# Prefetch and placement of the last gate-column weight block, with reordered start-up steps in the input projection

A Trainium2 kernel in raw Bass, reviewed for correctness before it was run.

## The reference

~~~python
import math
import jax, jax.numpy as jnp
from jax import lax
import numpy as np
D_MODEL = 1024
BATCH = 1
SEQ = 512
DEPTH = 2
N_A = DEPTH // 2
N_B = DEPTH - N_A
N_HEADS = 16
HEAD_DIM = D_MODEL // N_HEADS
D_FF = 4 * D_MODEL
CONV_W = 3
Q_BLOCK = 128
N_MOD = 6
EPS = 1e-6
kernel_name = "yoco_shortconv_fox_adaln_trunk"
def rms_norm(x, g):
    xf = x.astype(jnp.float32)
    y = xf * lax.rsqrt(jnp.mean(xf * xf, axis=-1, keepdims=True) + EPS)
    return y.astype(x.dtype) * g
def modulate(h, shift, scale):
    return h * (1 + scale[:, None, :]) + shift[:, None, :]
def short_conv_mixer(h, w_in, conv_w, w_out):
    d = h.shape[-1]
    u = h @ w_in
    b_g, c_g, xv = jnp.split(u, 3, axis=-1)
    z = c_g * xv
    zc = lax.conv_general_dilated(
        z, conv_w[:, None, :],
        window_strides=(1,), padding=[(CONV_W - 1, 0)],
        dimension_numbers=("NWC", "WIO", "NWC"),
        feature_group_count=d)
    return (b_g * zc) @ w_out
def squared_relu_mlp(h, w1, w2):
    a = jax.nn.relu(h @ w1)
    return (a * a) @ w2
def shared_kv(x, kv_norm_g, w_kv, k_norm_g, w_f, b_f):
    b, s, d = x.shape
    h = rms_norm(x, kv_norm_g)
    k, v = jnp.split(h @ w_kv, 2, axis=-1)
    k = rms_norm(k.reshape(b, s, N_HEADS, HEAD_DIM), k_norm_g)
    v = v.reshape(b, s, N_HEADS, HEAD_DIM)
    log_f = jax.nn.log_sigmoid((h @ w_f + b_f).astype(jnp.float32))
    F = jnp.cumsum(log_f, axis=1)
    return k, v, jnp.transpose(F, (0, 2, 1))
def fox_mixer(h, q_w, q_norm_g, o_w, k, v, F):
    b, s, d = h.shape
    nblk = s // Q_BLOCK
    q = rms_norm((h @ q_w).reshape(b, s, N_HEADS, HEAD_DIM), q_norm_g)
    q_blocks = q.reshape(b, nblk, Q_BLOCK, N_HEADS, HEAD_DIM).transpose(1, 0, 2, 3, 4)
    F_blocks = F.reshape(b, N_HEADS, nblk, Q_BLOCK).transpose(2, 0, 1, 3)
    offsets = jnp.arange(nblk, dtype=jnp.int32) * Q_BLOCK
    key_pos = jnp.arange(s, dtype=jnp.int32)
    scale = 1.0 / math.sqrt(HEAD_DIM)
    def one_block(args):
        qb, Fq, off = args
        logits = jnp.einsum("bqhd,bkhd->bhqk", qb, k).astype(jnp.float32) * scale
        logits = logits + (Fq[..., :, None] - F[..., None, :])
        q_pos = off + jnp.arange(Q_BLOCK, dtype=jnp.int32)
        causal = key_pos[None, :] <= q_pos[:, None]
        logits = jnp.where(causal[None, None], logits, -1e30)
        p = jax.nn.softmax(logits, axis=-1)
        return jnp.einsum("bhqk,bkhd->bqhd", p.astype(v.dtype), v)
    out = lax.map(one_block, (q_blocks, F_blocks, offsets))
    out = out.transpose(1, 0, 2, 3, 4).reshape(b, s, d)
    return out @ o_w
def setup_inputs(seed: int = 0) -> dict:
    key = jax.random.key(seed)
    ks = jax.random.split(key, 24)
    D, H, hd, FF = D_MODEL, N_HEADS, HEAD_DIM, D_FF
    nrm = lambda k, shape, s: jax.random.normal(k, shape, jnp.float32) * s
    gain = lambda k, shape: 1.0 + 0.05 * jax.random.normal(k, shape, jnp.float32)
    return {
        "x": nrm(ks[0], (BATCH, SEQ, D), 1.0),
        "c": nrm(ks[1], (BATCH, D), 1.0),
        "ada_w": nrm(ks[2], (DEPTH, D, N_MOD * D), 0.5 * D ** -0.5),
        "ada_b": nrm(ks[3], (DEPTH, N_MOD * D), 0.1),
        "norm_mix_g": gain(ks[4], (DEPTH, D)),
        "norm_mlp_g": gain(ks[5], (DEPTH, D)),
        "sc_w_in": nrm(ks[6], (N_A, D, 3 * D), D ** -0.5),
        "sc_conv": nrm(ks[7], (N_A, CONV_W, D), CONV_W ** -0.5),
        "sc_w_out": nrm(ks[8], (N_A, D, D), D ** -0.5),
        "kv_norm_g": gain(ks[9], (D,)),
        "w_kv": nrm(ks[10], (D, 2 * D), D ** -0.5),
        "k_norm_g": gain(ks[11], (hd,)),
        "w_f": nrm(ks[12], (D, H), 0.5 * D ** -0.5),
        "b_f": jax.random.uniform(ks[13], (H,), jnp.float32, 1.0, 6.0),
        "q_w": nrm(ks[14], (N_B, D, D), D ** -0.5),
        "q_norm_g": gain(ks[15], (N_B, hd)),
        "o_w": nrm(ks[16], (N_B, D, D), D ** -0.5),
        "mlp_w1": nrm(ks[17], (DEPTH, D, FF), D ** -0.5),
        "mlp_w2": nrm(ks[18], (DEPTH, FF, D), FF ** -0.5),
    }
def reference(x, c, ada_w, ada_b, norm_mix_g, norm_mlp_g, sc_w_in, sc_conv, sc_w_out,
              kv_norm_g, w_kv, k_norm_g, w_f, b_f, q_w, q_norm_g, o_w, mlp_w1, mlp_w2):
    c_act = jax.nn.silu(c)
    k = v = F = None
    for l in range(DEPTH):
        mod = c_act @ ada_w[l] + ada_b[l]
        sh_m, sc_m, g_m, sh_f, sc_f, g_f = jnp.split(mod, N_MOD, axis=-1)
        h = modulate(rms_norm(x, norm_mix_g[l]), sh_m, sc_m)
        if l < N_A:
            y = short_conv_mixer(h, sc_w_in[l], sc_conv[l], sc_w_out[l])
        else:
            i = l - N_A
            y = fox_mixer(h, q_w[i], q_norm_g[i], o_w[i], k, v, F)
        x = x + g_m[:, None, :] * y
        h = modulate(rms_norm(x, norm_mlp_g[l]), sh_f, sc_f)
        x = x + g_f[:, None, :] * squared_relu_mlp(h, mlp_w1[l], mlp_w2[l])
        if l == N_A - 1:
            k, v, F = shared_kv(x, kv_norm_g, w_kv, k_norm_g, w_f, b_f)
    return x
_drawn_inputs = setup_inputs
def setup_inputs(seed=0):
    import zlib
    import numpy as np
    out = dict(_drawn_inputs(seed))
    spreads = {}
    factors = {'kv_norm_g': 8.0, 'k_norm_g': 8.0, 'w_f': 8.0, 'q_norm_g': 8.0}
    for name, (base, spread) in spreads.items():
        noise = np.random.default_rng([zlib.crc32(name.encode()), seed]).standard_normal(out[name].shape)
        drawn = base * np.exp(spread * noise) if base else spread * noise
        out[name] = __import__('jax').numpy.asarray(drawn.astype(out[name].dtype))
    for name, factor in factors.items():
        out[name] = (out[name] * factor).astype(out[name].dtype)
    return out
~~~

## The kernel before

This version passed the check below.

Parts that the change does not touch are left out, as marked.

~~~python
from contextlib import ExitStack
import concourse.bass as bass
from concourse import mybir
F32 = mybir.dt.float32
F32R = mybir.dt.float32r
BF16 = mybir.dt.bfloat16
ALU = mybir.AluOpType
ACT = mybir.ActivationFunctionType
AX_X = mybir.AxisListType.X
P = 128
D = 1024
T = 512
KT = D // P
TT = T // P
FF = 4 * D
CH = FF // D
HEADS = 16
HD = D // HEADS
CONV = 3
NMOD = 6
EPS = 1e-6
MASKED = -1e30
WIN = 0
WOUT = WIN + 3 * KT
MLP0 = WOUT + KT
KVQ = MLP0 + 2 * CH * KT
OUT = KVQ + 3 * KT
MLP1 = OUT + KT
UPS = FF // P
PARTS = FF // T
LAST = PARTS - 1
PRODUCTS = [("a11", "b11", 0), ("s2", "t2", 1), ("s1", "t1", 2), ("a12", "b21", 0), ("s3", "t3", 1), ("s4", "b22", 2),
            ("a22", "t4", 1)]
PAIR_OF = {"a11": "p1", "b11": "p1", "s2": "p6", "t2": "p6", "s1": "p5", "t1": "p5", "a2": "p2", "b21": "p2",
           "s3": "p7", "t3": "p7", "s4": "p3", "b22": "p3", "t4": "p4"}
SECOND_HIGH = ("b11", "s2", "s1", "a2", "t3", "s4")
G_SUM_AT = {"s3": 1, "s1": 2, "s2": 3, "s4": 4}
W2_SUM_AT = {"t1": 1, "t2": 2, "t3": 3, "t4": 4}
AFTER = {"p1": 1, "p6": 2, "p5": 3, "p2": 4, "p7": 5, "p3": 6, "p4": 7}
W2_SLOT = {"b11": 0, "t2": 1, "t1": 2, "b21": 3, "t3": 4, "b22": 5, "t4": 6}
W2_GATED = ("b11", "b21", "t3", "b22")
G_SLOT = {"a11": 0, "s1": 1, "a12": 2, "a22": 3}
SUM_SLOT = {"s2": 0, "s3": 1, "s4": 2}
REGION_AFTER_LAST = [0, 1, 4, 5, 2, 3, 6, 7]
LAST_BANKS = [7, 0]
GROUP = 4
UNITS = KT
FIRST_BLOCKS = GROUP + 1
FIRST_BANK = [0, 1, 2, 3, 5]
ADA_SLOTS = 4
X_BANK = [0, 1, 2, 3, 7, 5, 7, 5]
STRIPS = 4
KVQ_ORDER = [("k", 0), ("v", 0), ("k", 1), ("q", 0), ("q", 1), ("v", 1)]
KVQ_ORDER += [(kind, j) for j in range(2, KT) for kind in "kqv"]
BLOCK_OF = {name: KVQ + n for n, name in enumerate(KVQ_ORDER)}
NORM_ORDER = [(kind, j) for j in range(KT) for kind in "kq"]
NORM_OF = {name: n for n, name in enumerate(NORM_ORDER)}
SQUARE_OF = {name: n for n, name in enumerate(name for name in KVQ_ORDER if name[0] != "v")}
KVQ_BANK = {(kind, j): 1 if kind == "k" else (0, 2)[(kind == "v") ^ j % 2] for kind, j in KVQ_ORDER}
KVQ_BANK["k", 1] = 7
MISC = 3
SUM_BANK = {name: MISC for name in KVQ_ORDER}
SUM_BANK["q", 0] = 5
SUM_BANK.update({("q", j): 7 for j in range(2, KT)})
SQUARE_SLOT = {name: 0 if name == ("q", 0) else 1 for name in KVQ_ORDER}
WHOLE_SQUARES = (("q", 0), ("q", 1))
PARTS_OF = {name: n for n, name in enumerate(name for name in NORM_ORDER if name not in WHOLE_SQUARES)}
R_C, R_MIX, R_MLP, R_CONV, R_KV, R_KN, R_QN = 0, 8, 24, 40, 64, 72, 73
ROWS = 74
P_OFF = [P * (qt * (qt + 1) // 2) for qt in range(TT)]
P_COLS = P * TT * (TT + 1) // 2
LOGITS_AT = {0: (4, 0), 1: (4, 2 * P), 2: (5, 0), 3: (6, 0)}
Q_TILES = (3, 2, 1, 0)
PT_AT = {0: 1, 1: 5, 3: 8, 2: 9}
PT_BLOCKS = 11
def yoco_trunk(nc, x_in, c_in, ada_w, ada_b, norm_mix_g, norm_mlp_g, sc_w_in, sc_conv, sc_w_out,
               kv_norm_g, w_kv, k_norm_g, w_f, b_f, q_w, q_norm_g, o_w, mlp_w1, mlp_w2, out):
    top = [-(-nc.sbuf_base // 64) * 64]
    def at(name, shape, dt, offset):
        return nc.alloc_sbuf_tensor_at(name, shape, dt, offset=offset)
    def size(shape, dt):
        n = 2 if dt == BF16 else 4
        for s in shape[1:]:
# ... lines 84 to 153 left out
    mask_b = new("mask_b", [P, P], BF16)
    neg_f = new("neg_f", [96, T], BF16)
    gate_row, = stacked(region_tv, [("gate_row", [P, 2, T], F32)])
    assert top[0] == region_tv + size([P, 2, T], F32)
    ident = new("ident", [P, P], F32)
    ones = new("ones", [P, P], F32)
    v_parts, = stacked(region_vp, [("v_parts", [P, TT, 4, HD], F32R)])
    spare_lo, = stacked(region_vp, [("spare_lo", [P, 1, KT, P], F32R)])
    spare_raw, = stacked(region_vp, [("spare_raw", [P, 1, KT, P], F32)])
    spare_hi, = stacked(region_kv + size([P, KT, T + CONV - 1], F32) + size([P, NMOD * D], F32) + size([P, 2, 2 * D], F32),
                        [("spare_hi", [P, 1, KT, P], F32R)])
    spare = (spare_hi, spare_lo)
    region_rows = region(2 * size([P, P], F32))
    rows_a, rows_b = stacked(region_rows, [("rows_a", [ROWS, P], F32), ("rows_b", [2 * NMOD * KT, P], F32)])
    fold, fold_sum = stacked(region_rows, [("fold", [P, NMOD, KT, STRIPS], F32), ("fold_sum", [P, P // STRIPS], F32)])
    cols = new("cols", [P, ROWS], F32)
    ada_bias = new("ada_bias", [P, 2 * NMOD * KT], F32)
    mod = new("mod", [P, 2 * NMOD * KT], F32)
    gains = new("gains", [P, 4, KT], F32)
    c_act = new("c_act", [P, KT], F32)
    c_tmp = new("c_tmp", [P, KT], F32)
    q_gain = new("q_gain", [P, 1], F32)
    k_gain = new("k_gain", [P, 1], F32)
    eps_col = new("eps_col", [P, 1], F32)
    tok = new("tok", [P, 4, TT], F32)
# ... lines 179 to 214 left out
    with ExitStack() as ctx:
        banks = ctx.enter_context(nc.psum_tensor("bank", [P, 8, T], F32))
        bank = [banks[:, i, :] for i in range(8)]
        def sem(name):
            return ctx.enter_context(nc.semaphore(name))
# ... lines 220 to 334 left out
        HALF = [slice(0, T // 2), slice(T // 2, T)]
        HALF_OUT = [slice(0, T), slice(T, 2 * T)]
        ALL = slice(0, T)
        SPLIT = 3
        SQ = [None] + [n * (KT - 1 + SPLIT - 1) for n in range(3)]
# ... lines 340 to 342 left out
        FOLD_BANK = {ADA_GATE: 4, ADA_MLP: 5, ADA_GATE2: 6, ADA_ALL: 5}
        FOLD_PARTS = {ADA_GATE: (2, 3), ADA_MLP: (3, 5), ADA_GATE2: (5, 6), ADA_ALL: (0, NMOD)}
        FOLDS = {ADA_GATE: 1, ADA_MLP: 3, ADA_GATE2: 4, ADA_ALL: 4 + NMOD}
        M_MLP0, M_MIX1, M_MLP1 = UNITS + 1, UNITS + 2, UNITS + 3
        C_IDENT, C_EPS, C_ONES, C_IDENT_B, C_MASK, C_HEAD, C_NEG_F = 1, 2, 3, 4, 5, 7, 8
        W2_FREED = {"b11": 1, "t2": 2, "t1": 3, "b21": 4, "t3": 5, "b22": 6, "t4": 7}
        KEY_MOVES, QUERY_MOVES, PADS = 2, 2, 6
        OWN = [slice(0, HD), slice(HD, P)]
        @block.sync
        def _(sp):
# ... lines 353 to 389 left out
            sp.dma_start(bf_col[:], b_f.rearrange("(h a) -> h a", a=1)).then_inc(rows_more, 16)
            def ada_pair(s, layer, part, pair):
                rows = bass.ds(pair * 2, 2) if not isinstance(pair, int) else slice(2 * pair, 2 * pair + 2)
                at = bass.ds(part * D, D) if not isinstance(part, int) else slice(part * D, (part + 1) * D)
                sp.dma_start(ada_raw[:, s, :].rearrange("p (a c) -> p a c", a=2),
                             ada_w[layer].rearrange("(k p) n -> p k n", p=P)[:, rows, at]).then_inc(ada_more[s], 16)
            def blocks(first, n, source, ada=None):
                with sp.Fori(0, n // GROUP) as i:
                    for s in range(GROUP):
                        sp.wait_ge(pe_done, 4 * i + (first + s) - 3)
                        load_block(s, source(4 * i + s))
                        if ada and s % 2:
                            layer, part = ada
                            sp.wait_ge(ada_used, 4 * i + (first + s - 1) - 2 + 2 * KT)
                            ada_pair(s // 2, layer, part, 2 * i + s // 2)
            def one_group(first, n0, source, slot_free, ada=None):
                for s in range(GROUP):
                    sp.wait_ge(*slot_free(s))
                    load_block(s, source(n0 + s))
                    if ada and s % 2:
                        layer, part = ada
                        sp.wait_ge(ada_used, first + n0 + s - 1 - 2 + 2 * KT)
                        ada_pair(s // 2, layer, part, n0 // 2 + s // 2)
            def mlp(layer, first):
# ... lines 414 to 430 left out
            def last_mlp():
                up = columns(mlp_w1[1])
                w2 = mlp_w2[1].rearrange("(k p) n -> p k n", p=P)
                def load_up(n):
                    if n < UPS:
                        sp.wait_ge(pe_done, (MLP1 if n >= GROUP else OUT + GROUP) + n - 3)
                        load_block((MLP1 + n) % GROUP, up(n))
                def load_down(name, c, freed):
# ... lines 439 to 445 left out
                for n in range(GROUP):
                    load_up(n)
                sp.wait_ge(pe_done, OUT + 1)
                load_down("b11", 0, None)
                load_down("t3", 0, None)
                load_down("b22", 0, None)
                load_down("b21", 0, None)
                for n in range(GROUP):
                    load_up(GROUP + n)
                for c in range(LAST):
                    n0 = GROUP * (c + 2)
                    load_up(n0)
                    load_down("b11", c + 1, "p1")
                    load_up(n0 + 1)
                    load_down("b21", c + 1, "p2")
                    load_up(n0 + 2)
                    load_down("t3", c + 1, "p7")
                    load_down("b22", c + 1, "p3")
                    load_up(n0 + 3)
            for s in range(1, GROUP):
                sp.wait_ge(*((first_used, s + 1) if s < GROUP - 1 else (pe_done, GROUP)))
                load_block(s, c_g(GROUP + s))
                if s == 1:
                    sp.wait_ge(ms_ok, TT)
                    ada_pair(0, 0, 2, 0)
                if s == 2:
                    ada_pair(1, 0, 2, 1)
            for s in range(2):
                sp.wait_ge(ada_used, 2 * KT + 2 * s + 2)
                ada_pair(s, 0, 2, 2 + s)
            blocks(KT, KT, columns(sc_w_in[0], 2 * D), (0, 3))
            blocks(2 * KT, KT, columns(sc_w_in[0], 0), (0, 4))
            blocks(WOUT, GROUP, columns(sc_w_out[0]), (0, 5))
            for s in range(GROUP):
                sp.wait_ge(pe_done, WOUT + GROUP + s - 3)
                block = columns(sc_w_out[0])(GROUP + s)
                if s == 1:
                    sp.dma_start(spare_raw[:, 0, :, :], block).then_inc(raw_in[s], 16)
                else:
                    load_block(s, block)
                if s % 2:
                    sp.wait_ge(ada_used, WOUT + GROUP + s - 1 - 2 + 2 * KT)
                    ada_pair(s // 2, 0, 5, 2 + s // 2)
            mlp(0, MLP0)
# ... lines 490 to 518 left out
            for (kind, j), b in BLOCK_OF.items():
# ... lines 520 to 528 left out
                if freed and freed[0] == "k" and freed[1] >= 2:
                    rest_of_pair(freed[1] - 1)
                sp.wait_ge(pe_done, b - 3)
                src = q_w[0] if kind == "q" else w_kv
                c0 = j * P + (D if kind == "v" else 0)
# ... lines 534 to 538 left out
            for n in range(KT):
# ... lines 540 to 545 left out
                if n < GROUP:
                    sp.wait_ge(pe_done, OUT + n - 3)
                    load_block(n, o_block(n))
                    continue
                if n == GROUP:
                    rest_of_pair(KT - 1)
                    sp.wait_ge(pe_done, BLOCK_OF["q", KT - 1] + 1)
                sp.dma_start(out_raw[:, n - GROUP, :, :], o_block(n)).then_inc(out_raw_in[n - GROUP], 16)
            last_mlp()
# ... lines 555 to 567 left out
        def _(pool):
# ... lines 569 to 613 left out
            pool.wait_ge(fg_sum, 1)
            pool.wait_ge(lo_ok, BLOCK_OF["q", 1] + 1)
            link(pool.tensor_copy(neg_f[0:HEADS, :], f))
            link(pool.tensor_tensor(fg_u[:], f, neg_f[0:HEADS, :], ALU.subtract))
# ... lines 618 to 622 left out
        def _(pe):
            mm, turn = nc.tensor.matmul, nc.tensor.transpose
            def products(out, weights_hi, weights_lo, hi, lo, k, cols=ALL):
                mm(out[:, cols], weights_hi, hi[:, k, cols], start=(k == 0), stop=False)
                mm(out[:, cols], weights_hi, lo[:, k, cols], start=False, stop=False)
                return mm(out[:, cols], weights_lo, hi[:, k, cols], start=False, stop=(k == KT - 1))
            def part_of(b, s, out, hi, lo, tiles, ready=None, cols=ALL, weights=(w_hi, w_lo)):
                pe.wait_ge(lo_ok, b + 1)
                for k in tiles:
                    if ready:
# ... lines 633 to 635 left out
            def dense(g, jj, hi, lo, ready=None, between=None):
# ... lines 637 to 643 left out
                else:
                    last = part_of(b, s, out, hi, lo, range(KT), ready)
                last.then_inc(pe_done, 1)
            def layer(first, n, hi, lo, ready):
                with pe.Fori(0, n) as i:
                    for jj in range(GROUP):
                        dense(i + first, jj, hi, lo, ready if jj == 0 else None)
            def norm_sum(n, half):
# ... lines 652 to 656 left out
                pe.wait_ge(sq_half, norm_no(n, half))
                mm(out, ones[:], tb[:, 1 - half, cols], start=False, stop=True).then_inc(norm_pe, 1)
            def last_blocks(b, hi, lo, n, weights=(w_hi, w_lo)):
                def part(one, out, tiles, cols):
                    if one == WOUT + 5:
# ... lines 662 to 667 left out
                for one in blocks:
# ... lines 669 to 673 left out
                    else:
                        last = part(one, out, range(KT), HALF[1])
                    last.then_inc(pe_done, 1)
            def first_blocks(base, targets, n, third):
                def step(which, half, k):
# ... lines 679 to 702 left out
            def block_target(b, out):
                return out, lambda k: w_hi[:, b % GROUP, k, :], lambda k: w_lo[:, b % GROUP, k, :], pe_done, (lo_ok, b + 1)
            def ada_sums(n):
                first, last = FOLD_PARTS[n]
                cols_out = slice(0, KT * (last - first))
                pe.wait_ge(ada_folded, FOLDS[n])
                pe.wait_ge(ada_red, n)
                for i in range(STRIPS):
                    strip = mm(bank[FOLD_BANK[n]][32 * i:32 * i + 32, cols_out], fold_sum[:],
                               fold[:, first:last, :, i], start=True, stop=True, skip_group_check=True)
                strip.then_inc(ada_turned, 1)
            zeros = c_wide[:].rearrange("p k a -> p (k a)")
            def keep_busy(n, wide=True):
                for i in range(n):
                    mm(bank[0][:] if wide else bank[0][:, 0:2 * P], ones[:] if wide else zeros[:, 0:P],
                       x_rows[:, 0, 0:T] if wide else zeros, start=True, stop=True, skip_group_check=True)
            pe.wait_ge(wide_zero, 1)
            keep_busy(10, False)
            pe.wait_ge(consts, C_ONES)
            pe.wait_ge(rows_in, 16 * 3)
            turn(bank[7][:, 0:R_MLP], rows_a[0:R_MLP, :], ident[0:R_MLP, 0:R_MLP]).then_inc(cols_pe, 1)
            nb = 2 * NMOD * KT
            turn(bank[6][:, 0:nb], rows_b[:], ident[0:nb, 0:nb]).then_inc(cols_pe, 1)
            def inv_turn():
                pe.wait_ge(inv_ok, 1)
                for t in range(TT):
                    v = turn(bank[4][:, t * P:(t + 1) * P], tok[:, 3, t:t + 1].broadcast_to([P, P]), ident[:])
                v.then_inc(inv_turned, 1)
            def unit_strips(e, halves=(0, 1)):
                if e:
                    pe.wait_ge(ada_red, e)
                for half in halves:
                    pe.wait_ge(ada_in[e % ADA_SLOTS][half], 32 * (e // ADA_SLOTS + 1))
                    for i in range(STRIPS):
# ... lines 737 to 740 left out
                        if half:
                            strip.then_inc(ada_strip, 1)
            def unit_sum(e):
                pe.wait_ge(ada_taken, e + 1)
                for n in range(2):
# ... lines 746 to 749 left out
            def x_turn(j):
                if j == 4:
                    pe.wait_ge(cols_ok, 1)
                if j > 5:
                    pe.wait_ge(x_ok, j - 1)
                for t in range(TT):
                    if j == 0:
# ... lines 757 to 759 left out
            def first_weights(b, k):
# ... lines 761 to 763 left out
                return spare_hi[:, 0, k, :], spare_lo[:, 0, k, :]
            def first_products(k, blocks=range(FIRST_BLOCKS)):
                pe.wait_ge(lo_ok if k % 2 else first_lo_ok, k // 2 + 1)
                pe.wait_ge(hh_ok, H_MIX0 + k + 1)
                for b in blocks:
                    if k == 0:
                        pe.wait_ge(x_ok, b + 1 if b < GROUP else KT)
                    high, low = first_weights(b, k)
                    to = bank[FIRST_BANK[b]]
# ... lines 773 to 776 left out
                    if k == KT - 1:
                        last.then_inc(pe_done, 1)
                if b == FIRST_BLOCKS - 1 and k % 2 and k < KT - 1:
                    last.then_inc(first_used, 1)
            pe.wait_ge(cols_ok, 2)
            for j in range(4):
                x_turn(j)
            pe.wait_ge(c_ok, 2)
            unit_strips(0, (0,))
            x_turn(4)
            unit_strips(0, (1,))
            inv_turn()
            x_turn(5)
            unit_sum(0)
            x_turn(6)
            x_turn(7)
            pe.wait_ge(x_ok, 1)
            keep_busy(1)
            unit_strips(1, (0,))
            first_products(0, range(0, 1))
            unit_strips(1, (1,))
            first_products(0, range(1, 2))
            unit_sum(1)
            first_products(0, range(2, FIRST_BLOCKS))
            for k in range(1, KT - 1):
                unit_strips(k + 1)
                first_products(k, range(0, 1))
                unit_sum(k + 1)
                first_products(k, range(1, FIRST_BLOCKS))
            first_products(KT - 1)
            pe.wait_ge(rows_more, 16 * 8)
            pe.wait_ge(x_ok, KT)
            turn(bank[7][:, 0:ROWS], rows_a[:], ident[0:ROWS, 0:ROWS]).then_inc(cols_pe, 1)
            for jj in range(FIRST_BLOCKS - GROUP, GROUP):
                dense(1, jj, h_hi, h_lo)
            layer(2, 3 * KT // GROUP - 2, h_hi, h_lo, None)
            ada_sums(ADA_GATE)
            for jj in range(GROUP):
                dense(WOUT // GROUP, jj, g_hi, g_lo, (lambda k: pe.wait_ge(g_ok, G_CONV + k + 1)) if jj == 0 else None)
            ada_sums(ADA_MLP)
            for jj in range(GROUP - SPLIT):
                dense(WOUT // GROUP + 1, jj, g_hi, g_lo)
            pe.wait_ge(ada_red, ADA_GATE2)
            last_blocks(WOUT + KT - 1, g_hi, g_lo, 1)
            def open_mlp(first, h_base, n):
                pe.wait_ge(bank_free, first - 3)
                first_blocks(h_base, [block_target(first + i, bank[i]) for i in range(2)], n, (first + 2, bank[2]))
                part_of(first + 2, 2, bank[2], h_hi, h_lo, range(KT), cols=HALF[1]).then_inc(pe_done, 1)
            def mlp(first, h_base, g_base, n):
                def up(c):
# ... lines 827 to 845 left out
            def up_block(n):
                b = MLP1 + n
                pe.wait_ge(bank_free, MLP1 if n < GROUP + 2 else b - 1)
                part_of(b, b % GROUP, bank[6 + n % 2], h_hi, h_lo, range(KT)).then_inc(pe_done, 1)
            def three(out, g_cols, left, right, c, k, start, cols=ALL):
                g_high, g_low = (g_operand(left, c, low)[:, k, g_cols] for low in (False, True))
# ... lines 852 to 941 left out
            EARLY, LATE = range(0, KT // 2), range(KT // 2, KT)
# ... lines 943 to 1122 left out
        def _(act):
# ... lines 1124 to 1129 left out
            def split(g, jj, beside=0):
                g, jj = g + jj // GROUP, jj % GROUP
                act.wait_ge(raw_in[jj], 16 * g + (16 - 16 * beside))
                go(w_hi[:, jj, :, :], raw[:, jj, :, :], ACT.Copy).then_inc(hi_ok, 1)
            def split_spare():
                act.wait_ge(raw_in[1], 16 * (WOUT // GROUP + 1) + 16)
                go(spare_hi[:, 0, :, :], spare_raw[:, 0, :, :], ACT.Copy).then_inc(hi_ok, 1)
            def split_out(s):
                act.wait_ge(out_raw_in[s], 16)
                go(out_hi[:, s, :, :], out_raw[:, s, :, :], ACT.Copy).then_inc(hi_ok, 1)
            def groups(first, n, step, written_out=False):
                if written_out:
                    for j in range(n * GROUP):
# ... lines 1143 to 1157 left out
            def h_tile(m, j, hi, shift, cols=ALL):
                act.wait_ge(hs_ok, m + 1)
                if shift is None:
                    go(hi[:, j, cols], hs_slot(j, cols), ACT.Copy).then_inc(hh_ok, 1)
                else:
                    go(hi[:, j, cols], hs_slot(j, cols), ACT.Identity, bias=shift).then_inc(hh_ok, 1)
            def kv_tile(m, j, cols):
                act.wait_ge(hs_ok, m + 1)
                go(h_hi[:, j, cols], rms_tile(j, cols), ACT.Copy, scale=kv_gain(j)).then_inc(hh_ok, 1)
            def half_square(n, half, i, b):
                j = KT - SPLIT + i
# ... lines 1169 to 1198 left out
            def token_square(t):
                act.wait_ge(x_loaded[t], 16)
                go(x_sq[:, t, :], x_rows[:, t, :], ACT.Square, accum_out=tok[:, 0, t:t + 1]).then_inc(ms_ok, 1)
            def x_tile(j):
                act.wait_ge(x_turned, j + 1)
                go(x[:, j, :], bank[X_BANK[j]][:], ACT.Copy).then_inc(x_ok, 1)
            for t in range(TT):
                token_square(t)
# ... lines 1207 to 1209 left out
            act.wait_ge(consts, C_EPS)
            act.wait_ge(ms_ok, TT)
            link(go(tok[:, 1, :], tok[:, 0, :], ACT.Ln, bias=eps_col[:], scale=1.0 / D))
            go(tok[:, 1, :], tok[:, 1, :], ACT.Exp, scale=-0.5).then_inc(norm_y, 1)
            for j in range(5):
                x_tile(j)
            def split_first(k):
                act.wait_ge(raw_in[k // 2] if k % 2 else first_in[k // 2], 16)
                go(first_hi[:, k, :], first_raw[:, k, :], ACT.Copy).then_inc(hi_ok if k % 2 else first_hi_ok,
                                                                             2 if k == KT - 1 else 1)
                if k % 2 == 0:
                    act.wait_ge(*((spare_in[k // 2], 16) if k // 2 < KT // 2 - 1 else (raw_in[0], 32)))
                    go(spare_hi[:, 0, k:k + 2, :], spare_raw[:, 0, k:k + 2, :], ACT.Copy).then_inc(spare_hi_ok, 1)
            def first_tile(j):
                h_tile(H_MIX0 + j, j, h_hi, mcol(0, 0, j))
            split_first(0)
            x_tile(5)
            x_tile(6)
            first_tile(0)
            x_tile(7)
            for k in range(1, KT):
                split_first(k)
                first_tile(k)
            split(1, 1)
            def step_cg(g, jj, j):
                act.wait_ge(pe_done, 4 * g + jj + 1)
                of = bank[FIRST_BANK[j] if j < FIRST_BLOCKS else jj]
                go(z[:, bass.ds(j, 1), CONV - 1:] if not isinstance(j, int) else z[:, j:j + 1, CONV - 1:],
                   of.rearrange("p (a t) -> p a t", a=1), ACT.Copy).then_inc(bank_free, 1)
                if j >= 3:
                    split(g, jj + 3)
            def step_xv(g, jj, j):
                split(g, jj + 3)
            def step_bg(g, jj, j):
                act.wait_ge(bank_free, 4 * g + jj - 1)
                z_t = z[:, bass.ds(j, 1), CONV - 1:] if not isinstance(j, int) else z[:, j:j + 1, CONV - 1:]
                go(ta[:, jj % 2, :].rearrange("p (a t) -> p a t", a=1), z_t, ACT.Copy,
                   scale=col(cols, j + (R_CONV + 2 * KT))).then_inc(conv0, 1)
                act.wait_ge(bank_free, 4 * g + jj + 1)
                go(tile3(g_hi, j), tb[:, jj % 2, :], ACT.Copy).then_inc(g_hi_ok, 1)
                split(g, jj + 3)
            groups(WIN // GROUP, 2, step_cg, True)
# ... lines 1252 to 1262 left out
            def into_stream(first, n):
# ... lines 1264 to 1280 left out
                if n == 2:
                    act.wait_ge(wf_loaded, 16)
                    act.wait_ge(wf_zero, 2)
                    go(wf_hi[:, :, 0:HEADS], wf_raw[:], ACT.Copy).then_inc(wf_hi_ok, 1)
            into_stream(WOUT, 1)
            act.wait_ge(mod_ok, M_MLP0)
            norm_in_halves(1, WOUT + KT - 1, lambda m, j, cols: h_tile(H_MLP0 + m, j, h_hi, mcol(0, 3, j), cols))
            def mlp(first, g_base):
                def step_up(c):
                    def step(g, jj, j):
                        act.wait_ge(pe_done, 4 * g + jj + 1)
                        act.wait_ge(bank_free, 4 * g + jj)
                        act.wait_ge(g_ok, KT * c + j + (g_base - 1))
# ... lines 1294 to 1308 left out
            def last_mlp():
# ... lines 1310 to 1312 left out
                def squares(n):
                    b, c, high, k = MLP1 + n, n // GROUP, n // 2 % 2, n % 2
                    act.wait_ge(pe_done, b + 1)
                    act.wait_ge(bank_free, b)
                    if c >= 2:
# ... lines 1318 to 1323 left out
                def high_g(name, c):
# ... lines 1325 to 1333 left out
                    if name in SUM_SLOT:
                        if c:
                            act.wait_ge(product_done, 7 * (c - 1) + {"s2": 2, "s3": 5, "s4": 6}[name])
                        go(gs_hi[:, SUM_SLOT[name], :, :], gs_raw[:, SUM_SLOT[name], :, :],
                           ACT.Copy).then_inc(pair_hi_ok[PAIR_OF[name]], 1)
                    else:
                        go(ga_hi[c % 2][:, slots, :, :], ga_raw[c % 2][:, slots, :, :],
                           ACT.Copy).then_inc(pair_hi_ok[PAIR_OF[name]], 1)
                def high_w(name, c):
                    if c == LAST:
# ... lines 1344 to 1565 left out
        def _(dve):
# ... lines 1567 to 1609 left out
            def h_low(m, j, shift, hi, lo, cols=ALL):
                dve.wait_ge(hh_ok, m + 1)
                if shift is None:
                    tt(lo[:, j, cols], hs_slot(j, cols), hi[:, j, cols], ALU.subtract).then_inc(h_ok, 1)
                else:
                    stt(out=lo[:, j, cols], in0=hs_slot(j, cols), scalar=shift(j), in1=hi[:, j, cols],
                        op0=ALU.add, op1=ALU.subtract).then_inc(h_ok, 1)
            def times_rms(m, j, part):
                tt(rms_tile(j, part), x[:, j, part], rms[:, part], ALU.mult).then_inc(hs_ok, 1)
            def kv_low(m, j, part):
                dve.wait_ge(hh_ok, m + 1)
                stt(out=h_lo[:, j, part], in0=rms_tile(j, part), scalar=kv_gain(j), in1=h_hi[:, j, part],
                    op0=ALU.mult, op1=ALU.subtract).then_inc(h_ok, 1)
            def query_tile(j):
                dve.wait_ge(h_ok, H_Q + j - 3)
# ... lines 1625 to 1629 left out
            def half_tile(n, half, i, b, layer, part):
# ... lines 1631 to 1633 left out
                else:
                    dve.wait_ge(pe_done, one + 1)
                    dve.wait_ge(bank_free, one)
                stt(out=x[:, j, cols], in0=bank[4 * half + one % GROUP][:, cols], scalar=mcol(layer, part, j),
# ... lines 1638 to 1673 left out
            def ada_fold(part, used):
                dve.wait_ge(ada_used, used)
                one = part if isinstance(part, int) else bass.ds(part, 1)
                acc = (ada_acc[:, part * D:(part + 1) * D] if isinstance(part, int)
# ... lines 1678 to 1680 left out
                nc.vector.tensor_reduce(to, acc.rearrange("p (b c) -> p b c", c=32), AX_X, ALU.add,
                                        apply_transpose=True).then_inc(ada_folded, 1)
            def ada_finish(n, layer):
                first, last = FOLD_PARTS[n]
# ... lines 1685 to 1693 left out
                dve.wait_ge(mod_ok, count)
            def unit_acc(e):
                return ada_acc[:, 0:2 * D].rearrange("p (a e c) -> p a e c", a=2, e=UNITS)[:, :, e, :]
            def unit_take(e):
                acc = unit_acc(e)
                sums = bank[6][:, 0:2 * P].rearrange("p (a c) -> p a c", a=2)
                dve.wait_ge(ada_strip, (e + 1) * STRIPS)
                nc.vector.tensor_copy(acc, sums).then_inc(ada_taken, 1)
            def split_first(k):
                dve.wait_ge(hi_ok if k % 2 else first_hi_ok, k // 2 + 1)
                tt(first_lo[:, k, :], first_raw[:, k, :], first_hi[:, k, :],
                   ALU.subtract).then_inc(lo_ok if k % 2 else first_lo_ok, 2 if k == KT - 1 else 1)
                if k % 2 == 0:
                    dve.wait_ge(spare_hi_ok, k // 2 + 1)
                    tt(spare_lo[:, 0, k:k + 2, :], spare_raw[:, 0, k:k + 2, :], spare_hi[:, 0, k:k + 2, :],
                       ALU.subtract).then_inc(spare_lo_ok, 1)
            def unit_gain(e):
                both = lambda t: t[:, 0:2 * KT].rearrange("p (a b) -> p a b", a=2)[:, :, e:e + 1]
                dve.wait_ge(ada_turned, e + 1)
                tt(both(mod), bank[6][:, 0:2].rearrange("p (a b) -> p a b", a=2), both(ada_bias),
                   ALU.add).then_inc(ada_red, 1)
                dve.wait_ge(ada_red, e + 1)
                gain(0, 0, 1, R_MIX, e + 1, (e, e + 1))
            def first_tile(j):
                if j >= 4:
                    dve.wait_ge(h_ok, H_MIX0 + j - 3)
                dve.wait_ge(x_ok, j + 1)
                dve.wait_ge(inv_turned, 1)
                stt(out=hs_slot(j, ALL), in0=x[:, j, :], scalar=gains[:, 0, j:j + 1], in1=bank[4][:], op0=ALU.mult,
# ... lines 1723 to 1739 left out
            total, y, half_y2, inv = (tok[:, n, :] for n in range(4))
            link(stt(out=half_y2, in0=y, scalar=-0.5, in1=y, op0=ALU.mult, op1=ALU.mult))
            ts(total, total, 1.0 / D, EPS, ALU.mult, ALU.add).then_inc(norm_v, 1)
            dve.wait_ge(norm_v, 1)
            link(tt(half_y2, half_y2, total, ALU.mult))
            stt(out=inv, in0=half_y2, scalar=1.5, in1=y, op0=ALU.add, op1=ALU.mult).then_inc(inv_ok, 1)
            for k in range(KT):
                unit_take(k)
                unit_gain(k)
                first_tile(k)
                split_first(k)
                first_low(k)
            split(1, 1)
            dve.wait_ge(cols_pe, 3)
            nc.vector.tensor_copy(cols[:, R_MLP:ROWS], bank[7][:, R_MLP:ROWS]).then_inc(cols_ok, 1)
            dve.wait_ge(cols_ok, 3)
            link(ts(q_gain[:], cols[:, R_QN:R_QN + 1], -HD ** -0.5, None, ALU.mult))
            link(ts(k_gain[:], cols[:, R_KN:R_KN + 1], -1.0, None, ALU.mult))
            link(nc.vector.tensor_reduce(fold_sum[:], ident[:].rearrange("p (r c) -> p c r", c=32), AX_X, ALU.add))
            dve.wait_ge(x_turned, KT)
            link(nc.vector.memset(z[:, :, 0:CONV - 1], 0.0))
            nc.vector.memset(ssum[:], 0.0).then_inc(ada_used, 2 * KT)
            def ada_step(g, jj, k, part):
                s, half = jj // 2, jj % 2
                acc = (ada_acc[:, part * D:(part + 1) * D] if isinstance(part, int)
                       else ada_acc[:, bass.ds(part * D, D)])
                dve.wait_ge(ada_more[s], 16 * g + 16)
                dve.wait_ge(ada_used, 4 * g + jj + 2 * KT)
                stt(out=acc, in0=ada_raw[:, s, half * D:(half + 1) * D], scalar=col(c_act, k), in1=acc,
                    op0=ALU.mult, op1=ALU.add).then_inc(ada_used, 1)
            dve.wait_ge(acc_zero, 1)
            def step_cg(g, jj, j):
                if j >= 3:
                    split(g, jj + 3)
                ada_step(g, jj, j, 2)
            def step_xv(g, jj, j):
                ada_step(g, jj, j, 3)
                dve.wait_ge(pe_done, 4 * g + jj + 1)
                dve.wait_ge(bank_free, 4 * g + jj)
                z_t = z[:, bass.ds(j, 1), CONV - 1:]
                tt(z_t, bank[jj][:].rearrange("p (a t) -> p a t", a=1), z_t, ALU.mult).then_inc(bank_free, 1)
                split(g, jj + 3)
            def step_bg(g, jj, j):
                s = jj % 2
                acc = ta[:, s, :].rearrange("p (a t) -> p a t", a=1)
# ... lines 1785 to 1788 left out
                stt(out=acc, in0=z[:, bass.ds(j, 1), 0:T], scalar=col(cols, j + R_CONV), in1=acc,
                    op0=ALU.mult, op1=ALU.add).then_inc(conv2, 1)
                dve.wait_ge(pe_done, 4 * g + jj + 1)
                dve.wait_ge(conv2, j + 1)
                tt(tb[:, s, :], bank[jj][:], ta[:, s, :], ALU.mult).then_inc(bank_free, 1)
                ada_step(g, jj, j, 4)
                dve.wait_ge(g_hi_ok, j + 1)
                dve.wait_ge(bank_free, 4 * g + jj + 1)
                tt(tile3(g_lo, j), tb[:, s, :], tile3(g_hi, j), ALU.subtract).then_inc(g_ok, 1)
                split(g, jj + 3)
            groups(WIN // GROUP, 2, step_cg, True)
# ... lines 1800 to 1804 left out
            def step_proj(layer, part, base, next_weights, behind=0):
                def step(g, jj, j):
                    dve.wait_ge(pe_done, 4 * g + jj + 1)
                    dve.wait_ge(bank_free, 4 * g + jj)
                    of = bank[4] if isinstance(g, int) and 4 * g + jj == OUT + GROUP else bank[jj]
# ... lines 1810 to 1820 left out
            def into_stream(first, n, layer, part, before_second_group=None):
# ... lines 1822 to 1847 left out
                if n == 2:
                    dve.wait_ge(wf_hi_ok, 1)
                    tt(wf_lo[:, :, 0:HEADS], wf_raw[:], wf_hi[:, :, 0:HEADS], ALU.subtract).then_inc(wf_ok, 1)
            def mlp_gain():
                ada_finish(ADA_MLP, 0)
# ... lines 1853 to 1858 left out
            def mlp(layer, first, g_base):
                def step_up(c, ada):
                    def step(g, jj, j):
# ... lines 1862 to 1865 left out
                        dve.wait_ge(g_hi_ok, KT * c + j + (g_base + 1))
                        tt(tile3(g_lo, j), tb[:, s, :], tile3(g_hi, j), ALU.subtract).then_inc(g_ok, 1)
                        if jj == 0:
                            split(g, 3)
# ... lines 1870 to 2157 left out
            GATED = [(0, 0), (1, 1), (0, 1), (1, 0)]
# ... lines 2159 to 2235 left out
_INS = ["x", "c", "ada_w", "ada_b", "norm_mix_g", "norm_mlp_g", "sc_w_in", "sc_conv", "sc_w_out",
        "kv_norm_g", "w_kv", "k_norm_g", "w_f", "b_f", "q_w", "q_norm_g", "o_w", "mlp_w1", "mlp_w2"]
def kernel(**inputs):
# ... lines 2239 to 2243 left out
    for name in _INS:
        a = np.ascontiguousarray(inputs[name])
        arrays[f"in_{name}"] = a
        args.append(nc.dram_tensor(f"in_{name}", a.shape, mybir.dt.from_np(a.dtype), kind="ExternalInput").ap())
    out = nc.dram_tensor("out", arrays["in_x"].shape, F32, kind="ExternalOutput").ap()
# ... lines 2249 to 2252 left out
~~~

## The change

Block 7 of the input projection gets its own buffers, `beside_raw`, `beside_hi` and `beside_lo`, laid over scratch that is idle at that stage. Its load no longer has to wait until the k-major first blocks release weight slot 3, and the first x_v block can be fetched sooner as well. Around this, the split of block 6 moves ahead of the evacuation loop. The first `unit_sum` and first h tile run earlier, the spare split yields to `first_low`, and the wide filler matmul is dropped.

~~~diff
--- before.py
+++ after.py
@@ -162,8 +162,12 @@
     spare_raw, = stacked(region_vp, [("spare_raw", [P, 1, KT, P], F32)])
     spare_hi, = stacked(region_kv + size([P, KT, T + CONV - 1], F32) + size([P, NMOD * D], F32) + size([P, 2, 2 * D], F32),
                         [("spare_hi", [P, 1, KT, P], F32R)])
     spare = (spare_hi, spare_lo)
+    region_ty = region_qk + size([P, 2, T], F32)
+    beside_hi, = stacked(region_tb, [("beside_hi", [P, 1, KT, P], F32R)])
+    beside_lo, = stacked(region_ty, [("beside_lo", [P, 1, KT, P], F32R)])
+    beside_raw, = stacked(region_ty, [("beside_raw", [P, 1, KT, P], F32)])
     region_rows = region(2 * size([P, P], F32))
     rows_a, rows_b = stacked(region_rows, [("rows_a", [ROWS, P], F32), ("rows_b", [2 * NMOD * KT, P], F32)])
     fold, fold_sum = stacked(region_rows, [("fold", [P, NMOD, KT, STRIPS], F32), ("fold_sum", [P, P // STRIPS], F32)])
     cols = new("cols", [P, ROWS], F32)
@@ -461,20 +465,30 @@
                     load_up(n0 + 2)
                     load_down("t3", c + 1, "p7")
                     load_down("b22", c + 1, "p3")
                     load_up(n0 + 3)
-            for s in range(1, GROUP):
-                sp.wait_ge(*((first_used, s + 1) if s < GROUP - 1 else (pe_done, GROUP)))
-                load_block(s, c_g(GROUP + s))
-                if s == 1:
-                    sp.wait_ge(ms_ok, TT)
-                    ada_pair(0, 0, 2, 0)
-                if s == 2:
-                    ada_pair(1, 0, 2, 1)
+            sp.wait_ge(first_used, 2)
+            load_block(1, c_g(GROUP + 1))
+            sp.dma_start(beside_raw[:, 0, :, :], c_g(GROUP + 3)).then_inc(raw_in[3], 16)
+            sp.wait_ge(ms_ok, TT)
+            ada_pair(0, 0, 2, 0)
+            sp.wait_ge(first_used, 3)
+            load_block(2, c_g(GROUP + 2))
+            ada_pair(1, 0, 2, 1)
+            x_v = columns(sc_w_in[0], 2 * D)
+            sp.wait_ge(pe_done, FIRST_BLOCKS)
+            load_block(0, x_v(0))
             for s in range(2):
                 sp.wait_ge(ada_used, 2 * KT + 2 * s + 2)
                 ada_pair(s, 0, 2, 2 + s)
-            blocks(KT, KT, columns(sc_w_in[0], 2 * D), (0, 3))
+            for n in range(KT):
+                s = n % GROUP
+                if n:
+                    sp.wait_ge(pe_done, KT + n - 3)
+                    load_block(s, x_v(n))
+                if s % 2:
+                    sp.wait_ge(ada_used, 3 * KT + n - 3)
+                    ada_pair(s // 2, 0, 3, n // 2)
             blocks(2 * KT, KT, columns(sc_w_in[0], 0), (0, 4))
             blocks(WOUT, GROUP, columns(sc_w_out[0]), (0, 5))
             for s in range(GROUP):
                 sp.wait_ge(pe_done, WOUT + GROUP + s - 3)
@@ -711,14 +725,11 @@
                     strip = mm(bank[FOLD_BANK[n]][32 * i:32 * i + 32, cols_out], fold_sum[:],
                                fold[:, first:last, :, i], start=True, stop=True, skip_group_check=True)
                 strip.then_inc(ada_turned, 1)
             zeros = c_wide[:].rearrange("p k a -> p (k a)")
-            def keep_busy(n, wide=True):
-                for i in range(n):
-                    mm(bank[0][:] if wide else bank[0][:, 0:2 * P], ones[:] if wide else zeros[:, 0:P],
-                       x_rows[:, 0, 0:T] if wide else zeros, start=True, stop=True, skip_group_check=True)
             pe.wait_ge(wide_zero, 1)
-            keep_busy(10, False)
+            for _ in range(10):
+                mm(bank[0][:, 0:2 * P], zeros[:, 0:P], zeros, start=True, stop=True, skip_group_check=True)
             pe.wait_ge(consts, C_ONES)
             pe.wait_ge(rows_in, 16 * 3)
             turn(bank[7][:, 0:R_MLP], rows_a[0:R_MLP, :], ident[0:R_MLP, 0:R_MLP]).then_inc(cols_pe, 1)
             nb = 2 * NMOD * KT
@@ -785,14 +796,12 @@
             unit_strips(0, (0,))
             x_turn(4)
             unit_strips(0, (1,))
             inv_turn()
+            unit_sum(0)
             x_turn(5)
-            unit_sum(0)
             x_turn(6)
             x_turn(7)
-            pe.wait_ge(x_ok, 1)
-            keep_busy(1)
             unit_strips(1, (0,))
             first_products(0, range(0, 1))
             unit_strips(1, (1,))
             first_products(0, range(1, 2))
@@ -806,10 +815,12 @@
             first_products(KT - 1)
             pe.wait_ge(rows_more, 16 * 8)
             pe.wait_ge(x_ok, KT)
             turn(bank[7][:, 0:ROWS], rows_a[:], ident[0:ROWS, 0:ROWS]).then_inc(cols_pe, 1)
-            for jj in range(FIRST_BLOCKS - GROUP, GROUP):
+            for jj in range(FIRST_BLOCKS - GROUP, GROUP - 1):
                 dense(1, jj, h_hi, h_lo)
+            pe.wait_ge(bank_free, GROUP)
+            part_of(KT - 1, 0, bank[GROUP - 1], h_hi, h_lo, range(KT), weights=(beside_hi, beside_lo)).then_inc(pe_done, 1)
             layer(2, 3 * KT // GROUP - 2, h_hi, h_lo, None)
             ada_sums(ADA_GATE)
             for jj in range(GROUP):
                 dense(WOUT // GROUP, jj, g_hi, g_lo, (lambda k: pe.wait_ge(g_ok, G_CONV + k + 1)) if jj == 0 else None)
@@ -1223,21 +1234,27 @@
             def first_tile(j):
                 h_tile(H_MIX0 + j, j, h_hi, mcol(0, 0, j))
             split_first(0)
             x_tile(5)
+            first_tile(0)
             x_tile(6)
-            first_tile(0)
             x_tile(7)
             for k in range(1, KT):
                 split_first(k)
                 first_tile(k)
             split(1, 1)
+            split(1, 2)
+            def split_beside():
+                act.wait_ge(raw_in[3], 32)
+                go(beside_hi[:, 0, :, :], beside_raw[:, 0, :, :], ACT.Copy).then_inc(hi_ok, 1)
             def step_cg(g, jj, j):
                 act.wait_ge(pe_done, 4 * g + jj + 1)
                 of = bank[FIRST_BANK[j] if j < FIRST_BLOCKS else jj]
                 go(z[:, bass.ds(j, 1), CONV - 1:] if not isinstance(j, int) else z[:, j:j + 1, CONV - 1:],
                    of.rearrange("p (a t) -> p a t", a=1), ACT.Copy).then_inc(bank_free, 1)
-                if j >= 3:
+                if j == 1:
+                    split_beside()
+                if j >= FIRST_BLOCKS:
                     split(g, jj + 3)
             def step_xv(g, jj, j):
                 split(g, jj + 3)
             def step_bg(g, jj, j):
@@ -1702,8 +1719,9 @@
             def split_first(k):
                 dve.wait_ge(hi_ok if k % 2 else first_hi_ok, k // 2 + 1)
                 tt(first_lo[:, k, :], first_raw[:, k, :], first_hi[:, k, :],
                    ALU.subtract).then_inc(lo_ok if k % 2 else first_lo_ok, 2 if k == KT - 1 else 1)
+            def split_first_spare(k):
                 if k % 2 == 0:
                     dve.wait_ge(spare_hi_ok, k // 2 + 1)
                     tt(spare_lo[:, 0, k:k + 2, :], spare_raw[:, 0, k:k + 2, :], spare_hi[:, 0, k:k + 2, :],
                        ALU.subtract).then_inc(spare_lo_ok, 1)
@@ -1748,9 +1766,11 @@
                 unit_gain(k)
                 first_tile(k)
                 split_first(k)
                 first_low(k)
+                split_first_spare(k)
             split(1, 1)
+            split(1, 2)
             dve.wait_ge(cols_pe, 3)
             nc.vector.tensor_copy(cols[:, R_MLP:ROWS], bank[7][:, R_MLP:ROWS]).then_inc(cols_ok, 1)
             dve.wait_ge(cols_ok, 3)
             link(ts(q_gain[:], cols[:, R_QN:R_QN + 1], -HD ** -0.5, None, ALU.mult))
@@ -1767,10 +1787,15 @@
                 dve.wait_ge(ada_used, 4 * g + jj + 2 * KT)
                 stt(out=acc, in0=ada_raw[:, s, half * D:(half + 1) * D], scalar=col(c_act, k), in1=acc,
                     op0=ALU.mult, op1=ALU.add).then_inc(ada_used, 1)
             dve.wait_ge(acc_zero, 1)
+            def split_beside():
+                dve.wait_ge(hi_ok, KT)
+                tt(beside_lo[:, 0, :, :], beside_raw[:, 0, :, :], beside_hi[:, 0, :, :], ALU.subtract).then_inc(lo_ok, 1)
             def step_cg(g, jj, j):
-                if j >= 3:
+                if j == 1:
+                    split_beside()
+                if j >= FIRST_BLOCKS:
                     split(g, jj + 3)
                 ada_step(g, jj, j, 2)
             def step_xv(g, jj, j):
                 ada_step(g, jj, j, 3)
~~~

## The check

The check is the build for the chip, then a run in the instruction-level simulator with its race detector on. The run must end, and the outputs must be finite and agree with the reference within bounds. The ways it can end:

A. it passes
B. a data race: two accesses to the same memory (SBUF, PSUM or DRAM) that nothing orders, a PSUM bank conflict among them
C. a semaphore race: a wait that different increments can meet, or an increment or clear that is not ordered with a wait and can change what the wait sees
D. deadlock or hang: instructions wait on each other for ever, whether the build finds the cycle, the simulator stops, or the run times out
E. NaN or inf turns up in an output or on the way
F. wrong values: finite, but they differ from the reference by more than the check allows
G. a read of memory that was never written or still holds another tile's data, or an access out of bounds
H. the build refuses the kernel: no space, an operand or instruction that the hardware rules do not allow, or a check of the builder such as low-precision accumulation
I. the chip stops the program with an error

## The review, before the run

**Weight counts.**
- `split_first` brings `hi_ok` and `lo_ok` to 5, since k = 7 adds 2.
- `split(1, 1)` gives 6, `split(1, 2)` gives 7 and `split_beside` gives 8. The j = 5 step gives 9 for block 8.
- PE waits `lo_ok >= b + 1`, so block 7 waits for 8. DVE's `dve.wait_ge(hi_ok, KT)` also matches.
- The guard `j >= FIRST_BLOCKS` skips exactly the two splits that moved (old j = 3 and j = 4). Safe.

**PSUM.**
- Block 7 writes `bank[3]` after `pe.wait_ge(bank_free, GROUP)`, so blocks 0–3 have been evacuated.
- `unit_sum(0)` uses bank 6, and `x_turn(5)` uses bank 5.
- The filler's `x_ok` wait survives inside `first_products`. Safe.

**x_v loads.**
- `x_v(0)` waits for `pe_done` 5, and n = 1..7 wait for `KT + n - 3`, as before.
- The ada waits `3 * KT + n - 3` give 22, 24, 26, 28, the old values. Pairs are 0..3 and slots alternate. Safe.

**Deadlock.**
- ACT's `first_tile(0)` now precedes `x_tile(6)`. It needs DVE's first tile, which needs `unit_sum(0)`, now issued before `x_turn(5)`.
- `x_turn(7)` needs `x_ok` 6, which `x_tile(5)` supplies before `first_tile(0)`.
- `split_first_spare` after `first_low` waits only on ACT work already issued.
- SP issues the beside load before any `ada_used` wait. No cycle found.

**Memory.**
- `beside_lo` over `beside_raw` is an identical-address in-place subtract, the same pattern as `spare_lo` over `spare_raw`.
- ACT writes `beside_hi` after `pe_done` 2, when all k = 7 h tiles should be consumed. `tb` is next written in `step_bg`, after block 7.
- `beside_raw` is filled from `first_used` 2 onward. That is safe only if nothing such as an hs slot lives at `region_ty`. The layout lines are not shown, so some risk of a data race stays.
- `split(1, 2)` still follows a load gated by `first_used` 3, so w slot 2 no longer holds first weights that PE needs.

**Semaphore `raw_in[3]`: the place that deserves the least trust.** It counts two loads here.
- The first is the k = 7 slice of `first_raw`. ACT consumes it in `split_first(7)` with `act.wait_ge(raw_in[k // 2] ..., 16)`.
- The second is now `sp.dma_start(beside_raw[:, 0, :, :], c_g(GROUP + 3)).then_inc(raw_in[3], 16)`.

Before the change, the second increment of `raw_in[3]` came after `pe_done >= GROUP`. PE had then finished k = 7 products, so ACT had already passed its wait for 16.

Now the only gate is `sp.wait_ge(first_used, 2)`. `first_used` rises after k = 1, 3 and 5, so 2 means that PE finished k = 3. That proves ACT passed `raw_in[1] >= 16`, which covers the slot 1 load. It proves nothing about `raw_in[3]`: ACT may still have `split_first(4)` to `split_first(7)` ahead of it.

The beside load can therefore be in flight while the wait for 16 is pending, and possibly beside the k = 7 load itself. The value 16 can be reached by all beside increments, or by a mix such as 8 + 8, with the k = 7 slice not landed. ACT would then split stale or unwritten `first_raw[:, 7, :]`.

The Trainium skill's DMA page says completion is not FIFO per issuing engine and asks for one semaphore per in-flight slot. Sharing the SP queue, if both loads do, would not help.

The visible reloads of a `raw_in` slot follow proof that its last count was consumed, and `spare_in`, `x_loaded` and `out_raw_in` are separate semaphores. The later wait for 32 is sound because it needs both loads. The wait for 16 is not, and the detector should flag it whatever the timing. A private semaphore, or the old `pe_done` gate, would close it.

Chances: A 12%, B 10%, C 71%, D 2%, E 1%, F 1%, G 2%, H 1%, I 0%.

Forecast: C

## The result

The version failed with a semaphore race.

~~~text
SemaphoreRace: Activation (I-7205) waits for semaphore $131 raw_in3 >= 16, which can be met by SP (I-198) (incremented it to 16) and also by SP (I-209) (incremented it to 32): on hardware the wait may pass after either.
~~~

## The repair

A later version passed the same check. Against the failing version:

~~~diff
--- before.py
+++ after.py
@@ -462,24 +462,25 @@
                     load_down("b11", c + 1, "p1")
                     load_up(n0 + 1)
                     load_down("b21", c + 1, "p2")
                     load_up(n0 + 2)
                     load_down("t3", c + 1, "p7")
                     load_down("b22", c + 1, "p3")
                     load_up(n0 + 3)
             sp.wait_ge(first_used, 2)
             load_block(1, c_g(GROUP + 1))
-            sp.dma_start(beside_raw[:, 0, :, :], c_g(GROUP + 3)).then_inc(raw_in[3], 16)
             sp.wait_ge(ms_ok, TT)
             ada_pair(0, 0, 2, 0)
             sp.wait_ge(first_used, 3)
             load_block(2, c_g(GROUP + 2))
             ada_pair(1, 0, 2, 1)
+            sp.wait_ge(hi_ok, KT // 2)
+            sp.dma_start(beside_raw[:, 0, :, :], c_g(GROUP + 3)).then_inc(raw_in[3], 16)
             x_v = columns(sc_w_in[0], 2 * D)
             sp.wait_ge(pe_done, FIRST_BLOCKS)
             load_block(0, x_v(0))
             for s in range(2):
                 sp.wait_ge(ada_used, 2 * KT + 2 * s + 2)
                 ada_pair(s, 0, 2, 2 + s)
             for n in range(KT):
                 s = n % GROUP
                 if n:
~~~

## Which parts matter

Each of these was run through the same check:

- only the part of the repair at lines 471 to 471 (from `sp.dma_start(beside_raw[:, 0, :, :], c_g(GROUP + 3)).then_inc(raw_in[3`) of the failing version: deadlocked ("DeadlockException: Deadlock detected! / simulate(): machine quiescent with 17 timeline(s) still parked — deadlock: /   core 0 I-1193: parked on SemWait { wait: SyncWait { sync_type: semaphore, id: 150, ant_name: Some("ada_folded"), wait_mode: sem_ge_imm, wait_value: Some(2), wait_reg: None }, receive_overhead_ns: 35 }")
- only the part of the repair at lines 477 to 477 (from `x_v = columns(sc_w_in[0], 2 * D)`) of the failing version: failed with a semaphore race, as before

## Why

**The fault.** `raw_in[3]` counts more than one load, and the second can be issued while ACT still has to wait for the first.

ACT's wait is in `split_first(7)`: `act.wait_ge(raw_in[k // 2] if k % 2 else first_in[k // 2], 16)`. With k = 7 this is `raw_in[3] >= 16`, the wait in the message. The second increment, to 32, is the `beside_raw` load `sp.dma_start(beside_raw[:, 0, :, :], c_g(GROUP + 3)).then_inc(raw_in[3], 16)`. The matching wait for 32 is in `split_beside`, and slot 3's x_v block is the one waited for at 48. The line that issues the first load is left out.

The `beside_raw` load is gated by `sp.wait_ge(first_used, 2)`. PE raises `first_used` after k = 1, 3 and 5, so 2 means k = 3 is finished. That needs ACT's h tile 3, which follows `split_first(3)`. ACT may still have `split_first(4)` to `split_first(7)` ahead of it. Nothing orders its wait for 16 before the second load, so either load's increments can help to meet it.

Before the change, this increment came after `pe_done` reached `GROUP`. That count needs k = 7 products, which wait for `lo_ok >= 4`. `lo_ok` is 3 after k = 5 and passes 4 only with DVE's `split_first(7)`, which itself follows ACT's. The wait for 16 had therefore already passed.

**The repair.** `sp.wait_ge(hi_ok, KT // 2)` asks for 4. ACT raises `hi_ok` to 1, 2 and 3 at k = 1, 3 and 5, and to 5 at k = 7. A value of at least 4 thus means that `split_first(7)` has completed and its wait has passed. The increment to 32 can no longer meet that wait. This cures the ordering; it does not merely silence the check.

**The partial runs.** Both halves are needed.

- With only the addition, the old load stays in its early place and the race remains.
- With only the removal, the `beside_raw` load never happens and the run deadlocks.

The deadlock follows from the code. In ACT's program, `split_beside` (at j = 1) stands before the evacuations for j = 2 and 3, and it waits for `raw_in[3] >= 32`. In PE's program, block 7 stands behind `pe.wait_ge(bank_free, GROUP)`, which needs those evacuations, and then behind `lo_ok >= 8`. In SP's program, the next load on slot 3 is `x_v(3)`, which waits for `pe_done >= 8`, and block 7 supplies that. SP stops even earlier, at `sp.wait_ge(ada_used, 2 * KT + 2 * s + 2)`, which asks for 18 at s = 0: `ada_used` stays at 17, because DVE's `ada_step` for j = 1 stands behind `dve.wait_ge(hi_ok, KT)`, and ACT's `split_beside` supplies the eighth. So ACT waits for SP, and SP for DVE and PE, which both wait for ACT. The one wait printed, `ada_folded` at 2, stands in lines left out. Reading it as a consequence of this cycle is an inference.

**What is not involved.** The early splits, the moved `unit_sum(0)` and `first_tile(0)`, `split_first_spare`, the x_v loop and the dropped filler are untouched by the repair, and the later version passes with them.

**Not settled.**

- The repaired load also stands later, behind `load_block(2, ...)` and `ada_pair(1, 0, 2, 1)`. Whether the wait alone, placed at the old position, would pass was not run.
- A private semaphore for the `beside_raw` load was not run either. It would leave the load early, and the runs do not show whether `region_ty` is free by then.
- No run shows wrong output values.

## On a chip

It could do harm: the Trainium skill's DMA page says that two in-flight DMAs sharing a semaphore can satisfy a wait before the first has fully landed, and reports stale partitions from this on trn2. Here ACT would split a `first_raw[:, 7, :]` that is partly not landed. Whether real timing ever brings the two loads that close together is not shown: the line that issues the first is left out, and no run on a chip is given.

## The review in hindsight

The forecast was right. The step that decided it was to ask what `first_used` = 2 proves about ACT's progress. It covers slot 1, whose count ACT takes in `split_first(3)`, but not slot 3, whose count is taken in `split_first(7)`. Comparing this with the old `pe_done` gate showed which ordering had been lost.

One sentence claims too much: "The value 16 can be reached by all beside increments, or by a mix such as 8 + 8". The tool names SP for both increments. If both loads spread over the same 16 engines, the DMA page's strongly ordered increments mean that an engine's increment for the later load lands after its writes for the earlier one. Sixteen increments from the `beside_raw` load would then imply that the first load had landed too. The mix is the real danger: eight engines finish both loads while the other eight have not finished the first.

The closing remark offered a private semaphore or the old `pe_done` gate. Neither was run, and the first would leave open the memory question about `region_ty` that the review itself raised.

## What to carry to other kernels

When a load is moved earlier, check its completion semaphore as well as its buffer: a new buffer does not help if the semaphore still has an unconsumed wait for a lower count that either load's increments can help to meet. For each reused DMA semaphore that has a wait for a lower count, find the gate of the second load and show that it implies that the first load has landed, for example because the wait on the first has already passed in the consuming engine. A gate that proves this for one slot may prove nothing for the next, so work out with numbers which trip each counter value stands for.
